# A change to a kernel

A Trainium2 kernel in raw Bass. Each change is traced through the code before it is run; then its result is given, and at the end why.

## The inputs

From the reference program:

~~~python
D_MODEL = 1024
BATCH = 1
SEQ = 512
DEPTH = 1
HEAD_DIM = 64
ROPE_DIM = HEAD_DIM // 4
ROPE_THETA = 500000.0
DIFF_HEADS = 4
DIFF_V_DIM = 2 * HEAD_DIM
NSA_HEADS = 8
NSA_KV_HEADS = 2
NSA_GROUP = NSA_HEADS // NSA_KV_HEADS
N_BRANCH = 3
CMP_BLOCK = 32
CMP_STRIDE = 16
CMP_HIDDEN = 4 * HEAD_DIM
SEL_BLOCK = 64
SEL_TOP_N = 16
WINDOW = 512
D_FF = 2816
Q_BLOCK = 128
SEL_Q_CHUNK = 64
MIX_WIDTH = DIFF_HEADS * DIFF_V_DIM + NSA_HEADS * HEAD_DIM
IN_SIZES = (DIFF_HEADS * 2 * HEAD_DIM, DIFF_HEADS * 2 * HEAD_DIM, DIFF_HEADS * DIFF_V_DIM,
            NSA_HEADS * HEAD_DIM) + (NSA_KV_HEADS * HEAD_DIM,) * 6 + (NSA_HEADS * N_BRANCH,)
IN_WIDTH = sum(IN_SIZES)
EPS = 1e-6
NEG_INF = -1e30
FORCE_SCORE = 1e9
DEPTH_2 = 2
N_MEM = 256
MIX_WIDTH_2 = D_MODEL
MEM_HEADS = 4
MEM_WIDTH = MEM_HEADS * HEAD_DIM
MAIN_WIDTH = MIX_WIDTH_2 - MEM_WIDTH
SB_HEADS = MAIN_WIDTH // HEAD_DIM
CONV_WIDTH = 3
D_FF_2 = -(-8 * D_MODEL // (3 * 256)) * 256
N_A_LAYERS = DEPTH_2 // 2
def setup_inputs(seed=0):
    out = dict(first_inputs(seed))
    for name, value in second_inputs(seed + 1).items():
        if name != "x":
            out[name + "_2"] = value
    return out
def setup_inputs(seed=0):
    import zlib
    import numpy as np
    out = dict(_drawn_inputs(seed))
    spreads = {}
    factors = {'lambda_k1': 8.0,
     'lambda_q2': 8.0,
     'cmp_pe_k': 8.0,
     'mix_norm_2': 3.147,
     'kv_norm_2': 37.273,
     'ffn_norm_2': 4.401,
     'mem_norm_2': 8.0,
     'final_norm_2': 8.23}
    for name, (base, spread) in spreads.items():
        noise = np.random.default_rng([zlib.crc32(name.encode()), seed]).standard_normal(out[name].shape)
        drawn = base * np.exp(spread * noise) if base else spread * noise
        out[name] = jnp.asarray(drawn.astype(out[name].dtype))
    for name, factor in factors.items():
        out[name] = (out[name] * factor).astype(out[name].dtype)
    return out
~~~

## The kernel

This version passes the check below. Parts that the changes do not touch are left out, as marked.

~~~python
from contextlib import ExitStack
import numpy as np
import concourse.bass as bass
from concourse import mybir
P = 128
S = 512
NT = S // P
D = 1024
KC = D // P
FF = 2816
FC = FF // P
M = 256
DH = 64
# ... lines 14 to 16 left out
NCMP = 31
NG = 2
LAMBDA_INIT = 0.2
QSCALE = DH ** -0.5
RING = 4
LOADS = RING // 2
PARTS = [("gu0", 2 * FC), ("down0", FC), ("mem0", 4),
         ("proj1", 31), ("out1", 8), ("gu1", 2 * FC), ("down1", FC), ("mem1", 4),
# ... lines 25 to 28 left out
for _name, _n in PARTS:
    U0[_name] = _u
    _u += _n
NUNITS = _u
NLOAD = -(-NUNITS // RING) * RING
GAINS = ["mem", "ff1_pre", "ff1_post", "mix_pre", "mix_post", "ff2_pre", "ff2_post",
         "mixA", "ffnA", "kv", "mixB", "ffnB", "final"]
GCOL = {g: KC * i for i, g in enumerate(GAINS)}
C_SUB = KC * len(GAINS)
C_LAM = C_SUB + 1
C_PE = C_LAM + 4
# ... lines 40 to 46 stand in the diff
NORMS = [("ff1_pre", KC), ("mem", 0), ("ff1_post", KC), ("mix_pre", KC),
         ("sub0", 1), ("sub1", 1), ("sub2", 1), ("sub3", 1), ("mix_post", KC), ("ff2_pre", KC),
         ("ff2_post", KC), ("mixA", KC), ("ffnA", KC), ("mixB", KC), ("ffnB", KC), ("final", KC)]
NIDX, SQ0, ADD0 = {}, {}, {}
_q = _a = 0
for _i, (_name, _n) in enumerate(NORMS):
    NIDX[_name], SQ0[_name], ADD0[_name] = _i, _q, _a
    _q += _n
    _a += max(_n - 1, 0)
PROJ = {
    "mem0": [("mk", 0), ("mk", 1), ("mv", 0), ("mv", 1)],
    "proj1": ([("kc", 0), ("vc", 0)] + [("dv", j) for j in range(4)] + [("vs", 0), ("vw", 0), ("gl", 0)]
              + [x for j in range(4) for x in (("dk", j), ("w1k", j))] + [("ks", 0), ("kw", 0), ("dq", 0), ("dq", 1), ("w1v", 0), ("dq", 2), ("w1v", 1), ("dq", 3), ("w1v", 2),
                 ("nq", 0), ("w1v", 3), ("nq", 1), ("nq", 2), ("nq", 3)]),
    "mem1": [("mk", 2), ("mk", 3), ("mv", 2), ("mv", 3)],
# ... lines 62 to 69 left out
    if part not in MEM_BESIDE or slot < 4:
# ... lines 71 to 81 left out
TURNED = ("mv", "dv", "vs", "vw", "gl", "sv")
ROTARY = ("dk", "ks", "kw", "dq", "nq")
JOBS = {}
_t = _f = _tf = _rf = 0
for _part, _units in PROJ.items():
    JOBS[_part] = []
    _n = 0
    for _u, (_kind, _j) in enumerate(_units):
        _x = dict(kind=_kind, j=_j, u=U0[_part] + _u)
        if not _kind.startswith("w1"):
            _x.update(n=_n, t=_t, **bank_of(_part, _n, _t))
            _n += 1
            _t += 1
        if _kind in TURNED:
            _tf += 1
            _x.update(f=_f, c=_tf)
            _f += 1
        elif _kind in ROTARY:
            _rf += 1
            _x.update(f=_f, c=_rf)
            _f += 1
# ... lines 103 to 108 stand in the diff
def attention_quads(part):
    out = []
    if part == "mix1":
        for c in range(4):
            out.append(dict(kind="diff", half=0, blocks=NT, first=True, last=True, end=True,
                            members=[dict(chunk=c, tile=i, blocks=i + 1) for i in range(NT - 1, -1, -1)]))
        for i in TILE_ORDER:
            for half in range(2):
                for b, kind in enumerate(("sel", "cmp", "win")):
                    nb = 1 if kind == "cmp" else i + 1
# ... lines 119 to 144 left out
def number_quads():
    plans, s, q, e, o = {}, 0, 0, 0, 0
    for part in ("mix1", "mixA", "mixB"):
# ... lines 148 to 160 left out
EVENTS = {part: attention_events(qs) for part, qs in ATT.items()}
QUADS = [x for part in ("mix1", "mixA", "mixB") for x in ATT[part]]
SUB_AT = 6
TILE_END = {t: n for n, t in enumerate(t for t, x in enumerate(ATT["mix1"]) if x["end"] and t >= 4)}
# ... lines 165 to 169 left out
SIDE = {"ff1": 2, "proj1": 2, "ff2": 2, "projA": 2, "ffnA": 2, "projB": 2, "kv": 2, "ffnB": 2}
SSQ_AT = {"ff1": 3, "proj1": 3, "ff2": 3, "projA": 3, "ffnA": 3, "projB": 3, "ffnB": 3}
# ... lines 172 to 175 left out
def program(nc, xT, memT, wstream, small, consts, constsb, out):
# ... lines 177 to 179 left out
    with ctx:
        def sb(name, shape, dt=F):
            return ctx.enter_context(nc.sbuf_tensor(name, shape, dt))
        def sem(name):
            return ctx.enter_context(nc.semaphore(name))
# ... lines 185 to 187 left out
        W = sb("WORK", [P, FC, S])
        RAW = sb("RAW", [P, RING, D])
        WH = sb("WH", [P, RING, KC, P], R)
        WL = sb("WL", [P, RING, KC, P], R)
# ... lines 192 to 195 left out
        SQ = sb("SQ", [P, 2, S])
        TMP = sb("TMP", [P, 2, S])
# ... lines 198 to 201 left out
        PT = sb("PT", [P, 2, S])
        CST = sb("CST", [P, NCONST])
        CSB = sb("CSB", [P, NCONSTB], BF)
# ... lines 205 to 210 left out
        GATE = sb("GATE", [P, NT, 24])
        LAM = sb("LAM", [P, 8])
        HID = sb("HID", [P, 2, 2, 2 * NCMP])
# ... lines 214 to 217 left out
        LT = sb("LT", [P, 2, S])
        PS = ctx.enter_context(nc.psum_tensor("PS", [P, 8, S], F))
        Q = W
        V_DIFF = W[:, 14:18, :]
        V_SEL = W[:, 18, :].rearrange("p (t c) -> p t c", t=NT)
        V_WIN = W[:, 19, :].rearrange("p (t c) -> p t c", t=NT)
        V_SB = W[:, 14:20, :].rearrange("p a b -> p (a b)").rearrange("p (t c) -> p t c", t=NT)
        ASLOT = [PB[:, 2, :], PB[:, 3, :], W[:, 20, :], W[:, 21, :]]
        LSLOT = [PB[:, 0, :], PB[:, 1, :], LT[:, 0, :], LT[:, 1, :]]
        ESLOT = [PT[:, 0, :], PT[:, 1, :], TMP[:, 0, :], TMP[:, 1, :]]
        PSLOT = [PB[:, m, :] for m in range(4)] + [W[:, 20, :], W[:, 21, :], Y0[:, :], ACC[:, :]]
        Z = W[:, 16:20, :].rearrange("p a b -> p (a b)").rearrange("p (t c) -> p t c", t=2)[:, :, 0:S + 2]
        BH = HH[:, :, :].rearrange("p a b -> p (a b)")[:, 0:16 * 2 * NCMP].rearrange("p (l n) -> p l n", l=16)
# ... lines 231 to 237 stand in the diff
        MEM_ACC = W[:, 8, 0:M]
        MEM_V = [W[:, 5, j * M:(j + 1) * M] for j in range(2)]
        YC = {k: W[:, 11 + k, :] for k in (1, 2, 3)}
        CSB_IN = W[:, 8:10, :].rearrange("p a b -> p (a b)")[:, 0:NCONSTB]
        IDB = CSB[:, B_ID:B_ID + P]
        def split_x(stage, k, cols=S):
            if stage.startswith("mem"):
                c, r = 4 + k // 2, slice((k % 2) * M, (k % 2 + 1) * M)
                return XH[:, c, r], XL[:, c, r]
            return XH[:, k, 0:cols], XL[:, k, 0:cols]
# ... lines 248 to 269 left out
        xn_ready = sem("xn_ready")
        x_ready = sem("x_ready")
        g_scaled = sem("g_scaled")
        silu_done = sem("silu_done")
        gu_free = sem("gu_free")
        h_ready = sem("h_ready")
        hk_hi = sem("hk_hi")
        hk_ready = sem("hk_ready")
        last_hi, last_ready = sem("last_hi"), sem("last_ready")
        y_done = sem("y_done")
        y0_done = sem("y0_done")
# ... lines 281 to 286 stand in the diff
        nmax_ready = sem("nmax_ready")
        exp_done = sem("exp_done")
        p_ready = sem("p_ready")
        tr_done = sem("tr_done")
        pt_ready = sem("pt_ready")
        pv_done = sem("pv_done")
        o_taken = sem("o_taken")
        dve_chain = sem("dve_chain")
        lam_prod, lam_sum, lam_exp = sem("lam_prod"), sem("lam_sum"), sem("lam_exp")
        eps_set = sem("eps_set")
        stacked = sem("stacked")
# ... lines 298 to 312 left out
        SBSTEPS = [(2 * c + r, j) for c in range(6) for j in range(NT - 1, -1, -1) for r in range(2)]
        def y_wait(eng, part, k):
            if part.startswith("out"):
                eng.wait_ge(unit_done, U0[part] + k + 1)
            elif k < KC - 1:
                eng.wait_ge(y_done, (KC - 1) * int(part[-1]) + k + 1)
            else:
                eng.wait_ge(unit_done, U0[part] + FC)
        def x_wait(eng, part, k):
            own = X_ON_DVE[part]
            a = sum(len(X_ON_DVE[p]) for p in POSTS[:POSTS.index(part)])
            if k in own:
                eng.wait_ge(xd_ready, a + own.index(k) + 1)
            else:
                eng.wait_ge(xp_ready, KC * POSTS.index(part) - a + k + 1 - sum(n < k for n in own))
        def mem_piece(k):
# ... lines 329 to 336 stand in the diff
            def load_x(j):
                sp.dma_start(X[:, 2 * j:2 * j + 2, :].rearrange("p a b -> p (a b)"),
                             xT[:, 2 * j * S:(2 * j + 2) * S]).then_inc(x_in[j], 16)
            sp.dma_start(SM[:, :], small).then_inc(small_in, 16)
            sp.dma_start(RAW[:, 0, :], wstream[0][:, 0:D]).then_inc(first_in, 16)
            load_x(0)
            sp.dma_start(RAW[:, 1, :], wstream[0][:, D:2 * D]).then_inc(loaded[0], 16)
            load_x(1)
            load_x(2)
            load_x(3)
            sp.dma_start(CST[:, :], consts).then_inc(consts_in, 16)
# ... lines 348 to 362 left out
        def _(pool):
# ... lines 364 to 381 left out
            def update_x(part, units=()):
                units = list(units)
                for k in range(KC):
# ... lines 385 to 387 left out
                    pool.tensor_tensor(X[:, k, :], X[:, k, :], TMP[:, k % 2, :],
# ... lines 389 to 415 left out
        def _(act):
# ... lines 417 to 435 left out
            def squares(name, src, n, ready=None, after=None):
                for k in range(n):
# ... lines 438 to 441 left out
                    act.activation(SQ[:, k % 2, :], src(k), ACT.Square).then_inc(sq_ready, 1)
# ... lines 443 to 522 left out
            def gate_up(l):
                u0 = U0[f"gu{l}"]
                def step(f, slot, i=None):
# ... lines 526 to 532 left out
                    act.activation(SQ[:, slot, :], TMP[:, slot, :], ACT.Silu).then_inc(silu_done, 1)
# ... lines 534 to 569 left out
            def exps(y):
                for j in range(2 if y["kind"] == "diff" else 1):
                    s, n, q = y["s"] + j, y["n"], y["p"] // 4
                    act.wait_ge(nmax_ready, s + 1)
                    if j:
                        dst = TMP[:, y["m"] % 2, 0:n]
# ... lines 576 to 599 left out
            def attention(part):
                events, turns = EVENTS[part]
                for k in range(len(events) + 3):
                    for x, b in turns.get(k, ()):
                        store(x, b)
                    if k < len(events):
                        for y in events[k]["members"]:
                            exps(y)
                        if part == "mix1" and events[k]["last"]:
# ... lines 609 to 614 left out
            def finish_heads(t):
                h = t - SUB_AT
                if 0 <= h < 4:
                    act.wait_ge(o_taken, h + 1)
                    if h:
                        act.wait_ge(ssq_done, NIDX[f"sub{h - 1}"] + 1)
                    squares(f"sub{h}", lambda k: W[:, h, :], 1)
                if 0 <= h - 2 < 4:
                    act.wait_ge(sub_ready, h - 1)
                    act.activation(XH[:, h - 2, :], W[:, h - 2, :], ACT.Copy).then_inc(xh_ready, 1)
                if 0 <= h - 1 < 4:
                    rstd(f"sub{h - 1}", 1, 7)
# ... lines 627 to 633 stand in the diff
                if x["kind"] == "mv":
                    dst, src = MV[:, j // 2, :, (j % 2) * P:(j % 2 + 1) * P], src[:, 0:2, :]
                elif x["kind"] == "dv":
                    dst = V_DIFF[:, :, j * P:(j + 1) * P]
                elif x["kind"] == "vs":
                    dst = V_SEL
                elif x["kind"] == "vw":
                    dst = V_WIN
                elif x["kind"] == "sv":
                    dst = V_SB[:, :, j * P:(j + 1) * P]
# ... lines 644 to 649 stand in the diff
                               ACT.Copy).then_inc(b_hi, 1)
            def gelu(kv):
                act.wait_ge(hid_turned, kv + 1)
                src = PS[:, 7, 0:P].rearrange("p (h n) -> p h n", h=2)[:, :, 0:2 * NCMP]
                act.activation(HID[:, kv, :, :], src, ACT.Gelu_apprx_tanh).then_inc(hid_ready, 1)
            def raw_hidden():
                act.activation(Y0[0:2 * NCMP, 0:256], PS[0:2 * NCMP, 6, 0:256], ACT.Copy).then_inc(hid_raw, 1)
            def sb_exp_ln(t):
                e = ESLOT[t % 4][:, 0:S - SBSTEPS[t][1] * P]
                act.wait_ge(sb_clip, t + 1)
# ... lines 660 to 662 left out
            def project(part):
                jobs = JOBS[part]
                for n, x in enumerate(jobs):
                    if n == len(jobs) - 1:
                        next_input(part, False)
                    if part == "kv" and n == len(jobs) - 1:
                        turn(jobs[n - 2])
# ... lines 670 to 672 left out
                    if n == len(jobs) - 1:
                        next_input(part, True)
                    round_unit(x["u"] + RING)
                    if n >= 2 and jobs[n - 2]["kind"] in TURNED and not (part == "kv" and n == len(jobs) - 1):
                        turn(jobs[n - 2])
                    if x["kind"] == "vc":
                        act.wait_ge(taken, x["t"] + 1)
                        for kv in range(2):
                            for g in range(NG):
                                for par in range(2):
# ... lines 683 to 688 stand in the diff
                        raw_hidden()
                    if x["kind"] == "kw":
                        round_b(1)
                    if (x["kind"], x["j"]) in HID_TURN:
                        gelu(HID_TURN.index((x["kind"], x["j"])))
                    k = mem_event(part, x.get("slot"))
                    if k is not None:
                        mem_step(MEM_BESIDE[part], k)
                for x in jobs[-2:]:
                    if x["kind"] in TURNED:
# ... lines 699 to 728 left out
            act.activation(SUMS[:, :, :].rearrange("p a b -> p (a b)"), CST[:, K_NEG:K_NEG + 2 * P],
# ... lines 730 to 736 left out
            project("proj1")
# ... lines 738 to 741 left out
            attention("mix1")
            split_tile(NT - 1)
# ... lines 744 to 784 left out
        def _(pe):
# ... lines 786 to 791 left out
            def features(u, bank, stage, cols=S, first=False, i=None, release=False):
                have(u, i)
                for k in range(KC):
                    if first:
                        pe.wait_ge(xn_ready, KC * XN[stage] + k + 1)
                    mm = three(PS[:, bank, 0:cols], WH[:, u % RING, k, :], WL[:, u % RING, k, :],
                               *split_x(stage, k, cols), k == 0, k == KC - 1)
                    if release and k < KC - 1:
                        mm.then_inc(xh_used, 1)
                mm.then_inc(unit_done, 1)
            def side_by_side(units, stage, alone=0, join=0):
                steps = [(k, units[0]) for k in range(alone)] + [(k, x) for x in units[1:] for k in range(alone)]
                steps += [(k, x) for k in range(alone, KC) for x in units]
                for n, (k, (u, bank)) in enumerate(steps):
# ... lines 806 to 811 left out
                    if k == 0 and join and (u, bank) == units[1]:
                        pe.wait_ge(taken, join)
                    if (u, bank) == units[0]:
                        pe.wait_ge(xn_ready, KC * XN[stage] + k + 1)
                    mm = three(PS[:, bank, :], WH[:, u % RING, k, :], WL[:, u % RING, k, :],
                               *split_x(stage, k), k == 0, k == KC - 1)
                    if k == KC - 1:
                        mm.then_inc(unit_done, 1)
            def mem_units(part, norm):
# ... lines 821 to 824 left out
                for j, x in enumerate(JOBS[part]):
# ... lines 826 to 831 left out
                    else:
                        pe.wait_ge(taken, JOBS[part][0]["t"] + 1)
                    for k in range(KC):
                        mm = three(PS[:, 1 + j % 3, 0:M], WH[:, u % RING, k, :],
# ... lines 836 to 840 left out
                    mm.then_inc(unit_done, 1)
            def ssq(name, bank):
                if name.startswith("sub"):
                    pe.wait_ge(sq_ready, SQ0[name] + 1)
                    src = SQ[:, 0, :]
# ... lines 846 to 869 left out
            def down(l):
                u0 = U0[f"down{l}"]
                def step(k, order=range(KC), i=None):
# ... lines 873 to 876 left out
                    for c in order:
                        if k == 0 and c == 0:
                            pe.wait_ge(gu_free, FC * (l + 1))
                        mm = three(PS[:, c, :], WH[:, u % RING, c, :], WL[:, u % RING, c, :],
                                   HH[:, k % 2, :], HL[:, k % 2, :], k == 0, False)
                    mm.then_inc(unit_done, 1)
# ... lines 883 to 891 left out
                for c in range(KC + LAG_C):
                    for k, bank in ((FC - 2, c), (FC - 1, c - LAG_C)):
# ... lines 894 to 901 left out
                                pe.wait_ge(hk_ready, (FC - 1) * (l + 1))
                            hi, lo = HH[:, k % 2, :], HL[:, k % 2, :]
                        mm = three(PS[:, bank, :], WH[:, (u0 + k) % RING, bank, :],
                                   WL[:, (u0 + k) % RING, bank, :], hi, lo, False, k == FC - 1)
                        if bank == KC - 1:
                            mm.then_inc(unit_done, 1)
                        elif k == FC - 1:
                            mm.then_inc(y_done, 1)
            def flip(x):
                f = x["f"]
# ... lines 912 to 925 stand in the diff
                have(u)
                if t == 0:
                    pe.wait_ge(b_ready, kv + 1)
                    if kv:
                        pe.wait_ge(hid_raw, 1)
                    else:
                        pe.wait_ge(rstd_ready, NIDX["mix_pre"] + 1)
                for n in range(4):
                    l = 4 * t + n
                    o = PS[0:2 * NCMP, 6, 0:256]
# ... lines 936 to 939 left out
                    mm = pe.matmul(o, BH[:, l, :], wl, start=False, stop=l == 15)
                mm.then_inc(unit_done, 1)
            def hidden_turned(kv):
                pe.wait_ge(hid_raw, kv + 1)
                for hc in range(2):
                    mm = pe.transpose(PS[:, 7, hc * DH:hc * DH + 2 * NCMP],
                                      Y0[0:2 * NCMP, hc * P:(hc + 1) * P], IDF[0:2 * NCMP, 0:2 * NCMP])
                mm.then_inc(hid_turned, 1)
            def sb_scores(t):
                h, j = SBSTEPS[t]
                if t == SB_AHEAD:
                    pe.wait_ge(turned, FLIPS[max(FLIPS) - 2]["c"])
                if t >= SBANKS:
                    pe.wait_ge(sb_a, (t | 1) - SBANKS + 1)
                r = slice(DH * (h % 2), DH * (h % 2) + DH)
# ... lines 955 to 959 left out
            def sb_tail(t):
# ... lines 961 to 964 left out
                for n in range(NT - j):
                    col, width, m = n * P, w - n * P, SUMS[:, 1 if n == 0 else 0, :]
                    for part in (XH, XL):
                        mm = pe.matmul(bank[:, col:w], m, part[:, (t - 2 * n) % 8, sb_cols(t - 2 * n, width)], start=False,
                                       stop=n == NT - j - 1 and part is XL, skip_group_check=True)
                mm.then_inc(sb_tri, 1)
            def sb_values(t):
# ... lines 972 to 975 left out
                if h % 2 == 0 and j == NT - 1 and c >= 2:
                    pe.wait_ge(sb_o, c - 1)
                r = slice(DH * (h % 2), DH * (h % 2) + DH)
                pe.matmul(PS[r, 6 + c % 2, j * P:S], V_SB[:, j, h * DH:(h + 1) * DH], ASLOT[t % 4][:, 0:w],
                          start=j == NT - 1, stop=j == 0, skip_group_check=True).then_inc(sb_pv, 1)
# ... lines 981 to 985 left out
            def project(part, stage, norm=None):
                jobs = JOBS[part]
                side = SIDE.get(stage, 1)
                mem = JOBS[MEM_BY[part]] if part in MEM_BY else None
                if side > 1:
                    if jobs[0]["free"] > 0:
                        pe.wait_ge(taken, jobs[0]["free"])
                    join = mem[3]["t"] + 1 if mem else max(jobs[1]["free"], 0)
                    side_by_side([(x["u"], x["bank"]) for x in jobs[:side]], stage,
# ... lines 995 to 998 left out
                for i, x in enumerate(jobs):
# ... lines 1000 to 1003 left out
                    else:
                        if x["free"] > 0:
                            pe.wait_ge(taken, x["free"])
                        if x["after"]:
                            pe.wait_ge(exp_done, ATT[MEM_BESIDE[part]][-1]["members"][-1]["s"] + 1)
                        if x["bank"] >= 6:
                            pe.wait_ge(o_taken, ATT["mixB"][-1]["o"] + 1)
                        if part == "kv" and i == len(jobs) - 1:
                            pe.wait_ge(taken, jobs[i - 2]["t"] + 1)
                            for t in range(0, SB_AHEAD, 2):
                                sb_pair(t)
                        features(x["u"], x["bank"], stage, first=x["n"] == 0,
# ... lines 1016 to 1022 stand in the diff
                    k = mem_event(part, x.get("slot"))
                    if k is not None:
# ... lines 1025 to 1036 stand in the diff
                if y["kind"] == "diff":
                    pair_scores(y)
                else:
                    two_scores(part, ys)
            def two_scores(part, ys):
                kind, n, s = ys[0]["kind"], ys[0]["n"], ys[0]["s"]
                if kind == "mem":
                    pe.wait_ge(exp_done, s)
                elif s >= 4:
                    pe.wait_ge(exp_done, s - 2)
                for y in ys:
                    c, i = y["chunk"], y["tile"]
                    r = slice(DH * y["side"], DH * y["side"] + DH)
# ... lines 1050 to 1057 left out
                    mm = pe.matmul(PS[:, score_bank(y), 0:n], Q[r, c, i * P:(i + 1) * P], k, start=True,
                                   stop=kind == "mem")
                    if kind == "mem":
                        mm.then_inc(qk_done, 1)
                if kind == "mem":
                    return
                for y in ys:
                    i = y["tile"]
                    if kind == "cmp":
                        mm = pe.matmul(PS[:, y["s"] % 4, 0:n], IDB, CSB[:, B_CMP + 32 * i:B_CMP + 32 * i + n],
                                       start=False, stop=True)
                    else:
                        mm = pe.matmul(PS[:, y["s"] % 4, n - P:n], IDB, CSB[:, B_CAUSAL:B_CAUSAL + P],
                                       start=False, stop=True)
                    mm.then_inc(qk_done, 1)
            def pair_scores(y):
# ... lines 1074 to 1076 left out
                for m in range(2):
                    r = slice(DH * m, DH * m + DH)
# ... lines 1079 to 1083 left out
            def transposes(x, b):
# ... lines 1085 to 1087 left out
                for y in x["members"]:
# ... lines 1089 to 1095 left out
                    mm = pe.transpose(PS[0:kp, 4 + e % 2, n * P:(n + 1) * P], src[:, b * P:b * P + kp], IDF)
                mm.then_inc(tr_done, 1)
            def values(part, x, b):
# ... lines 1099 to 1114 left out
                for g in range(2):
                    f, w = slice(g * DH, (g + 1) * DH), S // 2
# ... lines 1117 to 1123 left out
                    else:
                        v = MV[:, 0 if part == "mixA" else 1, b, (c - 6) * P + g * DH:(c - 6) * P + (g + 1) * DH]
                    mm = pe.matmul(o, v, PT[0:kp, e % 2, g * w:(g + 1) * w], start=start, stop=stop,
                                   skip_group_check=True)
                mm.then_inc(pv_done, 1)
            def attention(part):
                events, turns = EVENTS[part]
                for k in range(len(events) + 4):
# ... lines 1132 to 1137 left out
                    if part == "mix1" and k < len(events) and events[k]["last"] and 1 <= events[k]["t"] - SUB_AT <= 4:
# ... lines 1139 to 1151 left out
            def output(part, stage):
                order = OUT_ORDER[part]
                for units in ((0, 1), (2,), (3,), (4,), (5,), (6,), (7,)):
                    for j in units:
                        have(U0[part] + j)
                    for n, k in enumerate(order):
# ... lines 1158 to 1160 left out
                        for j in units:
                            u = U0[part] + j
                            mm = three(PS[:, j, :], WH[:, u % RING, k, :], WL[:, u % RING, k, :],
                                       XH[:, k, :], XL[:, k, :], n == 0, n == KC - 1)
                            if n == KC - 1:
                                mm.then_inc(unit_done, 1)
                            elif part != "out1" and j == KC - 1:
                                mm.then_inc(xh_used, 1)
# ... lines 1169 to 1171 left out
            project("proj1", "proj1", "mix_pre")
            w2 = SM[:, C_W2:C_W2 + 256].rearrange("p (v h d) -> p v h d", v=2, h=2)
            pe.wait_ge(hid_ready, 2)
            for g in range(NG):
                n = slice(g * NCMP, (g + 1) * NCMP)
                for hc in range(2):
                    pe.matmul(PS[g * DH:(g + 1) * DH, 6, 0:NCMP], w2[:, 0, hc, :], HID[:, 0, hc, n],
                              start=hc == 0, stop=hc == 1)
            for g in range(NG):
                n = slice(g * NCMP, (g + 1) * NCMP)
                for hc in range(2):
                    mm = pe.matmul(PS[0:NCMP, 7, g * DH:(g + 1) * DH], HID[:, 1, hc, n], w2[:, 1, hc, :],
                                   start=hc == 0, stop=hc == 1)
            mm.then_inc(cmp_done, 1)
            pe.wait_ge(turned, FLIPS[JOBS["proj1"][8]["f"]]["c"])
            pe.wait_ge(masks_ready, 1)
            attention("mix1")
# ... lines 1189 to 1201 left out
            for t in range(SB_AHEAD, n + LAG_V, 2):
# ... lines 1203 to 1210 left out
                if t == LAG_V:
                    pe.wait_ge(turned, FLIPS[max(FLIPS)]["c"])
# ... lines 1213 to 1221 left out
        def _(dve):
            chained = [0]
            def chain(ins):
                chained[0] += 1
                ins.then_inc(dve_chain, 1)
                dve.wait_ge(dve_chain, chained[0])
            def low(stage, name, k, src):
                dve.wait_ge(xh_ready, KC * XN[stage] + k + 1)
                hi, lo = split_x(stage, k)
                dve.scalar_tensor_tensor(lo, src, gain(name, k), hi.bitcast(F),
                                         ALU.mult, ALU.subtract).then_inc(xn_ready, 1)
            def add_squares(name, chunks=range(1, KC)):
                for k in chunks:
# ... lines 1235 to 1237 left out
                    dve.tensor_tensor(ACC[:, :], SQ[:, 0, :] if k == 1 else ACC[:, :],
                                      SQ[:, k % 2, :], ALU.add).then_inc(sq_added, 1)
# ... lines 1240 to 1244 left out
            def gate_up(l):
                u0 = U0[f"gu{l}"]
                dve.wait_ge(rstd_ready, NIDX[PRE[l]] + 1)
                def step(f, i=None):
# ... lines 1249 to 1253 left out
                    dve.tensor_tensor(TMP[:, s, :], RSTD[:, :], PS[:, 2 * s, :], ALU.mult).then_inc(g_scaled, 1)
                    dve.wait_ge(unit_done, u + 1)
                    dve.tensor_tensor(Y0[:, :], RSTD[:, :], PS[:, 2 * s + 1, :], ALU.mult).then_inc(gu_free, 1)
                    dve.wait_ge(gu_free, n)
                    dve.wait_ge(silu_done, n)
                    dve.tensor_tensor(h, SQ[:, s, :], Y0[:, :], ALU.mult).then_inc(h_ready, 1)
# ... lines 1260 to 1269 left out
            def down(l):
# ... lines 1271 to 1287 left out
                if l == 0:
                    dve.wait_ge(mem_sq, 1)
                    chain(dve.tensor_tensor(MEM_SQ[:, 0:4 * M], MEM_SQ[:, 0:4 * M], MEM_SQ[:, 4 * M:8 * M], ALU.add))
                    chain(dve.tensor_tensor(MEM_SQ[:, 0:2 * M], MEM_SQ[:, 0:2 * M], MEM_SQ[:, 2 * M:4 * M], ALU.add))
                    dve.tensor_tensor(MEM_ACC, MEM_SQ[:, 0:M], MEM_SQ[:, M:2 * M], ALU.add).then_inc(mem_sum, 1)
            def post(name, part, stage, nxt, mem=None):
# ... lines 1294 to 1298 left out
                for k in range(KC + 2):
                    if k < KC:
# ... lines 1301 to 1308 left out
                        dve.scalar_tensor_tensor(TMP[:, k % 2, :], y, gain(name, k),
                                                 RSTD[:, :], ALU.mult, ALU.mult).then_inc(y_scaled, 1)
                        if k in X_ON_DVE[part]:
                            dve.wait_ge(y_scaled, n + k + 1)
                            dve.tensor_tensor(X[:, k, :], X[:, k, :], TMP[:, k % 2, :],
# ... lines 1314 to 1319 left out
            def take_mem(x, j):
                dve.wait_ge(rstd_ready, NIDX["mem"] + 1)
                dve.wait_ge(unit_done, x["u"] + 1)
                dst = MK[:, x["j"] // 2, x["j"] % 2, :] if x["kind"] == "mk" else MEM_V[x["j"] % 2]
                dve.tensor_tensor(dst, RSTDM[:, :], PS[:, 1 + j % 3, 0:M],
                                  ALU.mult).then_inc(taken, 1)
# ... lines 1326 to 1329 left out
                        dve.tensor_tensor(X[:, k, :], X[:, k, :], PS[:, k, :], ALU.add).then_inc(x_ready, 1)
                    if k >= 1 and stage:
                        low(stage, nxt, k - 1, X[:, k - 1, :])
                    elif k >= 2:
                        add_squares(nxt, chunks=(k - 1,))
                if stage:
                    add_squares(nxt)
            def rope(x):
                f = x["f"]
                dst = W[:, {"dq": 0, "nq": 4, "dk": 8, "ks": 12, "kw": 13}[x["kind"]] + x["j"], :]
                if x["c"] >= 2:
# ... lines 1341 to 1348 stand in the diff
                if kv:
                    dve.wait_ge(b_ready, 1)
                for l in range(16):
                    src = PB[:, 2 * kv:2 * kv + 2, 2 * l:2 * l + 16 * (NCMP - 1) + 1:16]
                    dve.tensor_scalar(BT[:, 2 * NCMP * l:2 * NCMP * (l + 1)].rearrange("p (g c) -> p g c", g=NG), src,
                                      SM[:, C_PE + 16 * kv + l:C_PE + 16 * kv + l + 1], None,
                                      ALU.add).then_inc(b_tmp, 1)
            def low_b(kv):
                dve.wait_ge(b_hi, kv + 1)
                dve.tensor_tensor(HL[:, :, :].rearrange("p a b -> p (a b)")[:, 0:32 * NCMP], BT,
                                  HH[:, :, :].rearrange("p a b -> p (a b)")[:, 0:32 * NCMP].bitcast(F),
                                  ALU.subtract).then_inc(b_ready, 1)
            def conv_take(x, bank):
                c, rs = x["j"], RSTD[:, :]
                dst = {"cg": W[:, 12 + c % 2, :], "cu": TMP[:, 0, :], "cb": TMP[:, 1, :]}[x["kind"]]
                dve.tensor_tensor(dst, rs, bank, ALU.mult).then_inc(taken, 1)
            def conv(x):
# ... lines 1366 to 1368 left out
                if x["kind"] == "cu":
                    dve.wait_ge(taken, x["t"] + 1)
                    chain(dve.tensor_tensor(z[:, 2:S + 2], W[:, 12 + c % 2, :], TMP[:, 0, :], ALU.mult))
                    chain(dve.tensor_scalar(TMP[:, 0, :], z[:, 0:S], w[0], None, ALU.mult))
                    chain(dve.scalar_tensor_tensor(TMP[:, 1, :], z[:, 1:S + 1], w[1], TMP[:, 0, :],
                                                   ALU.mult, ALU.add))
                    chain(dve.scalar_tensor_tensor(TMP[:, 0, :], z[:, 2:S + 2], w[2], TMP[:, 1, :],
                                                   ALU.mult, ALU.add))
                elif x["kind"] == "cb":
                    dve.wait_ge(taken, x["t"] + 1)
                    dve.tensor_tensor(W[:, c, :], TMP[:, 0, :], TMP[:, 1, :], ALU.mult).then_inc(conv_done, 1)
# ... lines 1380 to 1426 left out
            def project(part, norm):
                dve.wait_ge(rstd_ready, NIDX[norm] + 1)
                jobs = JOBS[part]
                rs = RSTD[:, :]
                for i, x in enumerate(jobs + [dict(kind="end")]):
                    kind, j = x["kind"], x.get("j")
                    last = i == len(jobs) - 1
                    if last:
                        next_input(part, False)
                    if last and part == "kv":
                        for t in range(SB_AHEAD):
                            sb_step(t)
                    if "t" in x:
# ... lines 1440 to 1448 stand in the diff
                            dve.scalar_tensor_tensor(SQ[:, x["f"] % 2, :], bank, QSCALE, rs,
                                                     ALU.mult, ALU.mult).then_inc(taken, 1)
                        elif "f" in x:
                            dve.tensor_tensor(SQ[:, x["f"] % 2, :], rs, bank, ALU.mult).then_inc(taken, 1)
                        elif kind in ("qa", "qb"):
                            dve.scalar_tensor_tensor(W[:, j + (6 if kind == "qa" else 0), :], bank, QSCALE, rs,
                                                     ALU.mult, ALU.mult).then_inc(taken, 1)
                        else:
                            dst = {"kc": lambda: W[:, 20, :],
                                   "vc": lambda: W[:, 21, :], "sk": lambda: W[:, 8 + j, :]}[kind]()
                            dve.tensor_tensor(dst, rs, bank, ALU.mult).then_inc(taken, 1)
# ... lines 1460 to 1468 left out
                    prev = jobs[i - 1] if i else x
                    if prev["kind"] in ROTARY:
                        dve.wait_ge(taken, prev["t"] + 1)
# ... lines 1472 to 1486 left out
            def scales(ys):
                s = ys[0]["s"]
                dve.wait_ge(exp_done, s + 2)
                chain(dve.reciprocal(REC[:, s:s + 2], RSUM[:, s:s + 2]))
                for y in ys:
                    scale(y)
            def scale(y):
                s, n = y["s"], y["n"]
                p = PSLOT[4 * (y["p"] // 4 % 2) + y["m"]][:, 0:n]
                if y["kind"] == "diff":
                    p1 = TMP[:, y["m"] % 2, 0:n]
                    chain(dve.tensor_scalar(p1, p1, REC[:, s + 1:s + 2], LAM[:, 6:7], ALU.mult, ALU.mult))
                    dve.scalar_tensor_tensor(p, p, REC[:, s:s + 1], p1, ALU.mult,
                                             ALU.add).then_inc(p_ready, 1)
                    return
                if y["kind"] == "mem":
                    dve.tensor_scalar(p, p, REC[:, s:s + 1], None, ALU.mult).then_inc(p_ready, 1)
                else:
                    dve.tensor_scalar(p, p, REC[:, s:s + 1], GATE[:, y["tile"], y["gate"]:y["gate"] + 1],
                                      ALU.mult, ALU.mult).then_inc(p_ready, 1)
# ... lines 1507 to 1548 left out
            def finish_heads(t):
                h = t - SUB_AT - 3
                if 0 <= h < 4:
                    low_o("out1", (h,))
                h = t - SUB_AT - 2
                if 0 <= h < 4:
                    dve.wait_ge(rstd_ready, NIDX[f"sub{h}"] + 1)
                    chain(dve.scalar_tensor_tensor(W[:, h, :], W[:, h, :], SM[:, C_SUB:C_SUB + 1], RSTD[:, :],
                                                   ALU.mult, ALU.mult))
                    dve.tensor_scalar(W[:, h, :], W[:, h, :], 1.0 - LAMBDA_INIT, None,
                                      ALU.mult).then_inc(sub_ready, 1)
# ... lines 1560 to 1565 stand in the diff
            for name in ("ff1_post", "ff2_post"):
                g = SM[:, GCOL[name]:GCOL[name] + KC]
                chain(dve.tensor_scalar(g, g, 0.5, None, ALU.mult))
            for k in range(KC):
                low("ff1", "ff1_pre", k, X[:, k, :])
            add_squares("ff1_pre")
            dve.wait_ge(consts_in, 32)
            dve.tensor_copy(CSB[:, :], CSB_IN).then_inc(masks_ready, 1)
            dve.wait_ge(masks_ready, 1)
            dve.wait_ge(lam_exp, 1)
            chain(dve.tensor_tensor(LAM[:, 4:5], LAM[:, 3:4], LAM[:, 2:3], ALU.subtract))
            chain(dve.tensor_scalar(LAM[:, 6:7], LAM[:, 4:5], LAMBDA_INIT, None, ALU.subtract))
            gate_up(0)
            down(0)
            post("ff1_post", "down0", "proj1", "mix_pre", "mem0")
            project("proj1", "mix_pre")
            dve.wait_ge(turned, FLIPS[JOBS["proj1"][8]["f"]]["c"])
            g0 = GATE[:, :, :].rearrange("p t (h b) -> p t h b", b=3)[:, :, :, 0]
            chain(dve.tensor_tensor(g0, g0, CST[:, K_ROW:K_ROW + 32].rearrange("p (t h) -> p t h", t=NT),
                                    ALU.mult))
            attention("mix1")
            low_tile(NT - 1)
# ... lines 1588 to 1591 left out
            for s in range(2):
                chain(dve.memset(Z[:, s, 0:2], 0.0))
# ... lines 1594 to 1609 left out
            for k in range(KC):
                dve.scalar_tensor_tensor(W[:, k, :], X[:, k, :], gain("final", k), RSTD[:, :],
                                         ALU.mult, ALU.mult).then_inc(out_ready, 1)
# ... lines 1613 to 1615 left out
MEM_BY = {"proj1": "mem0", "projA": "mem1"}
# ... lines 1617 to 1620 left out
    return w.reshape(w.shape[0] // P, P, KC, P)
def gate_up_units(g, u):
    return np.stack([column_units(g), column_units(u)], axis=1).reshape(2 * FC, P, KC, P)
def compress_units(w):
    return w.reshape(4, 4, P, 2, P).transpose(0, 2, 1, 3, 4).reshape(4, P, 8, P)
def per_feature(g):
    return g.reshape(-1, P).T
def make_constants():
    c = np.zeros((P, NCONST), np.float32)
    r = np.arange(P)
    c[:, K_ONE:K_ONE + P] = 1.0
# ... lines 1632 to 1649 stand in the diff
    b[:, B_ID:B_ID + P] = np.eye(P)
    b[:, B_CAUSAL:B_CAUSAL + P] = np.where(r[None, :] <= r[:, None], 0.0, NEG)
    b[:, B_STRICT:B_STRICT + P] = np.where(r[:, None] < r[None, :], 0.0, NEG)
    end = 16 * np.arange(32) + 31
    for t in range(NT):
        b[:, B_CMP + 32 * t:B_CMP + 32 * t + 32] = np.where(end[None, :] <= (P * t + r)[:, None], 0.0, NEG)
    return c, b
def kernel(**inputs):
    import concourse.bacc as bacc
    from concourse.bass_utils import run_bass_kernel_spmd
    a = {k: np.asarray(v) for k, v in inputs.items()}
    w_in = a["w_in"][0]
    pair = np.concatenate([np.r_[DH * c:DH * (c + 1), DH * (c + 4):DH * (c + 5)] for c in range(4)])
    dq, dk, dv, nq = w_in[:, 0:512], w_in[:, 512:1024], w_in[:, 1024:1536], w_in[:, 1536:2048][:, pair]
    kc, vc, ks, vs, kw, vw = (w_in[:, 2048 + P * i:2048 + P * (i + 1)] for i in range(6))
    gl = np.concatenate([w_in[:, 2816:2840], np.zeros((D, P - 24), np.float32)], axis=1)
    blocks = {"kc": kc, "vc": vc, "dv": dv, "vs": vs, "vw": vw, "gl": gl, "dk": dk, "ks": ks, "kw": kw,
              "dq": dq, "nq": nq}
    blocks = {k: column_units(v) for k, v in blocks.items()}
    blocks["w1k"], blocks["w1v"] = compress_units(a["cmp_k_w1"][0]), compress_units(a["cmp_v_w1"][0])
    proj1 = np.stack([blocks[k][j] for k, j in PROJ["proj1"]])
    w_out = a["w_out"][0]
    w_out = np.concatenate([w_out[0:512], w_out[512:1024][pair]], axis=0)
    ain = a["a_in_2"][0]
    gate_b, gate_c, conv_u, qm = (ain[:, 0:768], ain[:, 768:1536], ain[:, 1536:2304], ain[:, 2304:2560])
    proj_a = np.stack([gate_c.reshape(D, 6, P), conv_u.reshape(D, 6, P), gate_b.reshape(D, 6, P)],
                      axis=2).reshape(D, 18 * P)
    proj_a = np.concatenate([qm, proj_a], axis=1)
    proj_b = a["b_in_2"][0]
    proj_b = np.concatenate([proj_b[:, 6 * P:], proj_b[:, :6 * P]], axis=1)
    parts = [gate_up_units(a["ff1_w_gate"][0], a["ff1_w_up"][0]), row_units(a["ff1_w_down"][0]),
             column_units(a["w_mem_kv_2"][0]), proj1, column_units(w_out),
# ... lines 1682 to 1687 left out
             np.zeros((NLOAD - NUNITS, P, KC, P), np.float32)]
    stream = np.concatenate([p.reshape(-1, P, D) for p in parts], axis=0)
    stream = stream.reshape(NLOAD // 2, 2, P, D).transpose(0, 2, 1, 3).reshape(NLOAD // 2, P, 2 * D)
    def col(v):
        return np.concatenate([v, np.zeros(P - v.shape[0], np.float32)])[:, None]
# ... lines 1693 to 1700 left out
    small += [a[n][0].reshape(2, P, DH).transpose(1, 0, 2).reshape(P, P) for n in ("cmp_k_w2", "cmp_v_w2")]
    small += [a["conv_w_2"][0].reshape(3, 6, P).transpose(2, 1, 0).reshape(P, 18)]
    small = np.concatenate(small, axis=1)
# ... lines 1704 to 1709 left out
    arrays = {k: np.ascontiguousarray(v) for k, v in arrays.items()}
    nc = bacc.Bacc("TRN2", target_bir_lowering=False, num_devices=1)
    args = [nc.dram_tensor(k, v.shape, mybir.dt.from_np(v.dtype), kind="ExternalInput").ap()
            for k, v in arrays.items()]
# ... lines 1714 to 1716 left out
    y = np.asarray(r.results[0]["outT"])
    return np.ascontiguousarray(y.transpose(2, 1, 0).reshape(1, S, D))
~~~

## The check

Each version is built for the chip and then run in the instruction-level simulator with its race detector on. The run must end, and the outputs must be finite and agree with the reference within bounds. A version can fail by a data race, a semaphore race, a deadlock, NaN or inf, wrong values, a read of memory that it has not written, or a refusal by the build. The simulator fills memory that was never written with NaN and refuses most reads of bytes that still belong to an earlier tile. The race detector takes semaphore waits and drains, with what follows from them, as order. Queue order serves between TensorE's matmuls and transposes, except in the row-tile case below; on another engine it does not order a compute instruction's write after an earlier compute instruction's read, whatever the distance. It also counts as data races, when nothing orders them, two engines on one PSUM bank and 32-partition quadrant, reads included; two matmuls from different row tiles of one tiling mode into one bank and quadrant; and two Pool instructions in which different Q7 cores both read or both write the same 16 partitions, the cores being counted from each operand's start partition. A wait on an engine's compute instruction covers its earlier compute instructions. Most reads of SBUF or PSUM bytes last written under another tensor's name are refused, padding included.

## Change 1, to the kernel above

~~~diff
--- before.py
+++ after.py
@@ -40,7 +40,7 @@
 C_W2 = C_PE + 32
 C_CONV = C_W2 + 256
 NSMALL = C_CONV + 18
-K_ONE, K_NEG, K_TRI, K_ID, K_PERM, K_MASK, K_COS, K_SIN, K_ROW = 0, 128, 256, 384, 512, 640, 768, 1280, 1792
+K_ONE, K_NEG, K_TRI, K_ID, K_COS, K_SIN, K_ROW = 0, 128, 256, 384, 512, 1024, 1536
 NCONST = K_ROW + 32
 B_ID, B_CAUSAL, B_STRICT, B_CMP = 0, 128, 256, 384
 NCONSTB = B_CMP + NT * 32
@@ -103,6 +103,8 @@
         JOBS[_part].append(_x)
 TAKEN = {p: max(x["t"] for x in v if "t" in x) + 1 for p, v in JOBS.items()}
 FLIPS = {x["f"]: x for v in JOBS.values() for x in v if "f" in x}
+for _f, _x in FLIPS.items():
+    _x["clear"] = max([FLIPS[g]["c"] for g in range(_f % 2, _f, 2) if FLIPS[g]["kind"] in TURNED], default=0)
 XN = {n: i for i, n in enumerate(
     ["ff1", "mem0", "proj1", "out1", "ff2", "mem1", "projA", "outA", "ffnA", "projB", "kv", "outB", "ffnB"])}
 XU = {n: i for i, n in enumerate(["mixA", "ffnA", "mixB", "ffnB"])}
@@ -231,7 +233,7 @@
         BL = HL[:, :, :].rearrange("p a b -> p (a b)")[:, 0:16 * 2 * NCMP].rearrange("p (l n) -> p l n", l=16)
         BT = PT[:, :, :].rearrange("p a b -> p (a b)")[:, 0:16 * 2 * NCMP]
         ONES, NEGS, TRI = CST[:, K_ONE:K_ONE + P], CST[:, K_NEG:K_NEG + P], CST[:, K_TRI:K_TRI + P]
-        IDF, PERM = CST[:, K_ID:K_ID + P], CST[:, K_PERM:K_PERM + P]
+        IDF = CST[:, K_ID:K_ID + P]
         COS, SIN = CST[:, K_COS:K_COS + S], CST[:, K_SIN:K_SIN + S]
         MEM_IN = W[:, 0:4, :].rearrange("p a b -> p (a b)")
         MEM_SQ = W[:, 4:8, :].rearrange("p a b -> p (a b)")
@@ -281,6 +283,7 @@
         y_scaled = sem("y_scaled")
         taken = sem("taken")
         flipped = sem("flipped")
+        rotated = [sem(f"rotated{i}") for i in range(2)]
         turned = sem("turned")
         roped = sem("roped")
         qk_done = sem("qk_done")
@@ -329,8 +332,6 @@
             return MEM_IN[:, k * M:(k + 1) * M]
         def flip_bank(x):
             return x["bank"] if x["kind"] == "sv" and x["j"] >= 4 else 4 + x["f"] % 2
-        def flip_wait(eng, f):
-            eng.wait_ge(turned if FLIPS[f]["kind"] in TURNED else roped, FLIPS[f]["c"])
         block = ctx.enter_context(nc.Block())
         @block.sync
         def _(sp):
@@ -627,7 +628,7 @@
                 if t - 3 in TILE_END:
                     split_tile(TILE_END[t - 3])
             def turn(x):
-                act.wait_ge(flipped, x["f"] + 1)
+                act.wait_ge(flipped, x["c"])
                 src = PS[:, flip_bank(x), :].rearrange("p (t c) -> p t c", t=NT)
                 j = x["j"]
                 func = ACT.Copy
@@ -644,6 +645,12 @@
                 else:
                     dst, src, func = GATE[:, :, :], src[:, :, 0:24], ACT.Sigmoid
                 act.activation(dst, src, func).then_inc(turned, 1)
+            def rotate(x):
+                act.wait_ge(taken, x["t"] + 1)
+                for a in (0, DH):
+                    for b in (0, 8):
+                        act.dma_start(LT[a + b:a + b + 8, x["c"] % 2, :],
+                                      SQ[a + 8 - b:a + 16 - b, x["f"] % 2, :]).then_inc(rotated[x["c"] % 2], 16)
             def round_b(kv):
                 act.wait_ge(b_tmp, 16 * (kv + 1))
                 act.activation(HH[:, :, :].rearrange("p a b -> p (a b)")[:, 0:32 * NCMP], BT,
@@ -683,6 +690,8 @@
                                     act.dma_start(PB[par * DH:(par + 1) * DH, 2 * kv + g, 0:S - 1],
                                                   W[g * DH:(g + 1) * DH, 20 + kv, par:par + S - 1]
                                                   ).then_inc(stacked, 16)
+                    if x["kind"] in ROTARY:
+                        rotate(x)
                     if x["kind"] == "vs":
                         round_b(0)
                     if x["kind"] == "ks" or (x["kind"], x["j"]) == ("nq", 1):
@@ -912,14 +921,11 @@
                 pe.wait_ge(taken, x["t"] + 1)
                 if x["kind"] == "sv" and x["j"] < 2:
                     pe.wait_ge(pt_ready, ATT["mixB"][-1]["e"] + ATT["mixB"][-1]["blocks"])
-                if f >= 2:
-                    flip_wait(pe, f - 2)
-                if x["kind"] in ROTARY:
-                    mm = pe.matmul(PS[:, flip_bank(x), :], PERM, SQ[:, f % 2, :], start=True, stop=True)
-                else:
-                    turned_in = MEM_V[x["j"] % 2] if x["kind"] == "mv" else SQ[:, f % 2, :]
-                    for t in range(2 if x["kind"] == "mv" else NT):
-                        mm = pe.transpose(PS[:, flip_bank(x), t * P:(t + 1) * P], turned_in[:, t * P:(t + 1) * P], IDF)
+                if x["clear"]:
+                    pe.wait_ge(turned, x["clear"])
+                turned_in = MEM_V[x["j"] % 2] if x["kind"] == "mv" else SQ[:, f % 2, :]
+                for t in range(2 if x["kind"] == "mv" else NT):
+                    mm = pe.transpose(PS[:, flip_bank(x), t * P:(t + 1) * P], turned_in[:, t * P:(t + 1) * P], IDF)
                 mm.then_inc(flipped, 1)
             def compress(x):
                 kv, t, u = int(x["kind"] == "w1v"), x["j"], x["u"]
@@ -1016,7 +1022,7 @@
                                  release=part in XH_USERS and i == len(jobs) - 1)
                     if i == SSQ_AT.get(stage, 1) - 1 and norm:
                         ssq(norm, 7)
-                    if i >= 1 and "f" in jobs[i - 1]:
+                    if i >= 1 and jobs[i - 1]["kind"] in TURNED:
                         flip(jobs[i - 1])
                     if (x["kind"], x["j"]) in HID_TURN:
                         hidden_turned(HID_TURN.index((x["kind"], x["j"])))
@@ -1025,12 +1031,15 @@
                         if k == 0:
                             pe.wait_ge(taken, jobs[3]["t"] + 1)
                         mem_step(MEM_BESIDE[part], k)
-                if "f" in jobs[-1] and part != "kv":
+                if jobs[-1]["kind"] in TURNED and part != "kv":
                     flip(jobs[-1])
             def scores(part, ys):
                 y = ys[0]
                 if part == "mix1" and y["s"] == 0:
                     pe.wait_ge(roped, 10)
+                    pe.wait_ge(taken, TAKEN["proj1"] - 1)
+                if part == "mix1" and y["s"] == 2:
+                    pe.wait_ge(taken, TAKEN["proj1"])
                 if y["p"] == 4 * 4:
                     pe.wait_ge(roped, 14)
                     pe.wait_ge(cmp_taken, 2)
@@ -1341,8 +1350,8 @@
                     dve.wait_ge(roped, x["c"] - 1)
                 dve.tensor_tensor(TMP[:, 0, :], SQ[:, f % 2, :], COS, ALU.mult).then_inc(dve_chain, 1)
                 chained[0] += 1
-                dve.wait_ge(flipped, f + 1)
-                chain(dve.tensor_tensor(TMP[:, 1, :], SIN, PS[:, 4 + f % 2, :], ALU.mult))
+                dve.wait_ge(rotated[x["c"] % 2], 64 * ((x["c"] + 1) // 2))
+                chain(dve.tensor_tensor(TMP[:, 1, :], SIN, LT[:, x["c"] % 2, :], ALU.mult))
                 dve.tensor_tensor(dst, TMP[:, 0, :], TMP[:, 1, :], ALU.add).then_inc(roped, 1)
             def build_b(kv):
                 dve.wait_ge(stacked, 16 * 8)
@@ -1440,9 +1449,8 @@
                         dve.wait_ge(unit_done, x["u"] + 1)
                         bank = PS[:, x["bank"], :]
                         if "f" in x and x["f"] >= 2:
-                            if FLIPS[x["f"] - 2]["kind"] in ROTARY:
-                                dve.wait_ge(roped, FLIPS[x["f"] - 2]["c"])
-                            dve.wait_ge(flipped, x["f"] - 1)
+                            past = FLIPS[x["f"] - 2]
+                            dve.wait_ge(roped if past["kind"] in ROTARY else flipped, past["c"])
                         if kind in ("cg", "cu", "cb"):
                             conv_take(x, bank)
                         elif kind in ("dq", "nq"):
@@ -1560,6 +1568,7 @@
                 if t - 4 in TILE_END:
                     low_tile(TILE_END[t - 4])
             dve.memset(EPSB[:, :], EPS).then_inc(eps_set, 1)
+            chain(dve.memset(LT[:, :, :], 0.0))
             dve.wait_ge(small_in, 16)
             dve.tensor_tensor(LAM[:, 0:2], SM[:, C_LAM:C_LAM + 2], SM[:, C_LAM + 2:C_LAM + 4],
                               ALU.mult).then_inc(lam_prod, 1)
@@ -1632,18 +1641,13 @@
     c[:, K_NEG:K_NEG + P] = -1.0
     c[:, K_TRI:K_TRI + P] = -(r[:, None] >= r[None, :]).astype(np.float32)
     c[:, K_ID:K_ID + P] = np.eye(P, dtype=np.float32)
-    for b in (0, DH):
-        for n in range(8):
-            c[b + n + 8, K_PERM + b + n] = -1.0
-            c[b + n, K_PERM + b + n + 8] = 1.0
-    c[:, K_MASK:K_MASK + P] = (r[:, None] < r[None, :])
     pos = np.arange(S, dtype=np.float32)
     inv = np.float32(500000.0) ** (-np.arange(0, 16, 2, dtype=np.float32) / np.float32(16))
     ang = (pos[None, :] * inv[:, None]).astype(np.float32)
     c[:, K_COS:K_COS + S] = 1.0
     for b in (0, 8, DH, DH + 8):
         c[b:b + 8, K_COS:K_COS + S] = np.cos(ang)
-        c[b:b + 8, K_SIN:K_SIN + S] = np.sin(ang)
+        c[b:b + 8, K_SIN:K_SIN + S] = np.sin(ang) if b % DH else -np.sin(ang)
     tok = r[:, None] + P * np.arange(NT)[None, :]
     c[:, K_ROW:K_ROW + 32] = np.repeat((tok >= 31), 8, axis=1)
     b = np.zeros((P, NCONSTB), np.float32)
~~~

### Trace

1. The hunks in order:
- Constants: PERM and MASK leave CST; COS 512, SIN 1024, ROW 1536, NCONST 1568.
- FLIPS gains `clear`. The PERM view and `flip_wait` go. Two semaphores `rotated[0..1]` arrive.
- `turn` waits `flipped >= x["c"]`.
- New ACT `rotate`: four DMAs from SQ to LT, called for each rotary job.
- PE `flip` serves turned kinds only; its call sites are filtered.
- `scores` gains two `taken` waits.
- `rope` reads LT instead of banks 4/5. The DVE take waits use `past["c"]`.
- DVE memsets LT at the start. Host tables: SIN is negated for b = 0 and 64.

2. CST layout. COS 512..1023, SIN 1024..1535, ROW 1536..1567, so NCONST = 1568 fits exactly. `CST[:, K_NEG:K_NEG + 2 * P]` still spans NEG and TRI, since 128 and 256 did not move. No printed line names K_PERM or K_MASK after the change. The left-out lines cannot be searched for them.

3. Numbering. mv0, mv1 have f = 0, 1 and c = 1, 2. Then dv0-3 have f 2..5, c 3..6; vs f 6, c 7; vw f 7, c 8; gl f 8, c 9. Rotary: dk0-3 f 9..12, c 1..4; ks 13/5; kw 14/6; dq0-3 f 15..18, c 7..10; nq0-3 f 19..22, c 11..14. For rotary jobs, c = f - 8 without a gap. Later, mem1's mv take f 23, 24 and c 10, 11.

4. Does `flipped` still agree with its waits? PE now increments only for turned kinds, in job order, which is c order. `turn(gl)` waits 9, the ninth flip. Take of dk0 (f 9, past vw) waits `flipped >= 8`; take of dk1 (past gl) waits 9. Take of dv0 (past mv0) waits 1, as before. Every printed user of the semaphore has been recounted.

5. `clear`. f 2: g = 0, c 1. f 8: latest even turned is 6, c 7. f 23: odd turned ones are 1, 3, 5, 7, giving 8; f 24 gives 9. f 25 (sv) gives 10, which is f - 2 as in the old code. Rotary jobs no longer write or read banks 4/5, so dropping `roped` from that wait loses no bank order. For sv j >= 4 the flip bank is the job's own bank, and the waits still name f - 2.

6. Values. For a = 0, b = 0: `LT[0:8] <- SQ[8:16]`; for b = 8: `LT[8:16] <- SQ[0:8]`; for a = 64 likewise. The old matrix gave -x[n+8] for the first eight and +x[n] for the next. SIN now carries the minus at b % 64 == 0. The product is the same.

7. Are the other 96 rows of LT NaN? `tensor_tensor(TMP[:, 1, :], SIN, LT[...])` reads all 128 partitions, and NaN times zero would stay NaN. `chain(dve.memset(LT[:, :, :], 0.0))` writes both halves first, under the same name. The other printed use is LSLOT, consumed in mixB, long after. `chain` raises its own counter, so later chain values shift with it.

8. First rotary, dk0, c 1. DVE writes SQ[1] and increments `taken`; ACT waits `taken >= t+1`, then issues four DMAs on rotated[1], 64 in all. The LT memset precedes that `taken` and was waited for, so memset against DMA is ordered. `rope` waits 64 * 1 = 64, the full count. SQ source and LT destination are disjoint.

9. Middle trip, c 3 on rotated[1]: wait 64 * 2 = 128. The Trainium skill's DMA page warns that two DMAs in flight on one semaphore can fill each other's counts. Can c 3 be issued before c 1 landed? Its rotate needs `taken` of f 11, whose take waits `roped >= 1`, and rope 1 follows the wait for 64. Inside one group only the full 64 is used. c 2 lies on rotated[0], wait 64 * (3 // 2) = 64. Last, c 14: 64 * (15 // 2) = 448, seven groups of even c. The counts are exact.

10. Slot reuse. LT[c%2] is rewritten at c + 2, after `roped >= c`, and that add follows the chained read of LT. SQ[f%2] is rewritten by take f + 2 after `roped >= c`, whose rope waited for the DMA that reads SQ. For the end: ACT's `squares("sub0", ...)` writes SQ[:, 0] after `o_taken`, a DVE increment later than rope(nq3), which waited 448. The DMA reads are therefore ordered before it.

11. Could ACT and DVE lock? ACT at dk0 waits taken(dk0); DVE needs PE unit dk0 and flipped 8. PE flips vw after gl's features, with `turned >= 6`, and turn(dv3) was issued at n = 7. gl's flip needs turned 7, issued at n = 8. Weights for dk0 were rounded four jobs earlier. DVE ropes a job one iteration after taking it, and ACT's rotate needs only the take. For ks, rotate precedes `raw_hidden()`, and taken(ks) needs PE ks and roped 3; PE waits hid_raw later. For kw, rotate precedes `round_b(1)`; its build_b call lies in left-out lines, but the kw take depends on neither b_hi nor b_tmp. No cycle appears in the printed lines.

12. Removed PE waits. Each rotary flip waited `taken` of its job, the last one `taken` of nq3. What now protects banks 0..3 at mix1? PE's `project` keeps `pe.wait_ge(taken, x["free"])`. `scores` at s = 0 adds TAKEN - 1 (through nq2), at s = 2 adds TAKEN (nq3). Diff scores take two banks per s step, 0/1 then 2/3. proj1 has 23 non-w1 jobs, so nq3 has n = 22; bank 2 if banks go round in four. `bank_of` is left out, so that is not confirmed.

13. Banks 6/7 without those waits: kv 1 compress waits hid_raw 1. hidden_turned(1) waits hid_raw 2, issued by ACT behind gelu(0) provided the first HID_TURN job precedes nq1, which is unseen. The w2 matmuls wait hid_ready 2. First mix1 transposes into 4/5 follow `turned >= 9`.

14. TMP at mix1: ACT `exps` writes TMP while rope(nq3) might use it? It waits `nmax_ready`, raised by DVE behind its whole project, so it is ordered. Q rows: dk and dq need roped 10, and nq is read after roped 14 at p == 16.

15. Operand legality: DMA SBUF to SBUF from ACT, fp32 both sides, eight partitions in dim 0, plain copy; DMA has no start-partition quadrant rule here. rope's two inputs both start at partition 0.

16. Weighing: the riskiest new access is the DMA read of SQ and write of LT under parity semaphores; `dve.wait_ge(roped if past["kind"] in ROTARY else flipped, past["c"])` closes it. What remains is nq3's unseen bank and any unseen use of a removed name. The forecast is that this version passes.

Verdict before the run: it passes the check (chance of passing: 86 in 100).

### Result

The version passed the check. It also gave the right result on a Trainium2 chip.

## Why change 1 passed

A near version failed with a data race:

~~~text
PsumBankConflict: PSUM bank conflict (core 0): DVE READ(PS) and the earlier PE WRITE(PS) both use PSUM bank 2, partitions 0-31, and nothing orders them: the earlier instruction is PE instruction #2382 and engine DVE is only synchronized with PE instructions through #2369.
Prior Instruction I-4567 :  PE Matmult out=[dt.float32@PS_set+1024:[[4096, 128], [1, 384]]] in=[dt.float32@WORK_set+4096:[[11264, 64], [1, 384]], dt.float32@WORK_set+256:[[11264, 64], [1, 128]]] start_tensor_calc=True stop_tensor_calc=False tile_size=(64, 128) tile_position=(0, 0) 
[cut]
~~~

From that version to this one:

~~~diff
--- before.py
+++ after.py
@@ -1038,4 +1038,7 @@
                 if part == "mix1" and y["s"] == 0:
                     pe.wait_ge(roped, 10)
+                    pe.wait_ge(taken, TAKEN["proj1"] - 1)
+                if part == "mix1" and y["s"] == 2:
+                    pe.wait_ge(taken, TAKEN["proj1"])
                 if y["p"] == 4 * 4:
                     pe.wait_ge(roped, 14)
~~~

The change takes rotary units out of `flip`, and with them `pe.wait_ge(taken, x["t"] + 1)`, whose last trip held PE until DVE had taken nq3. Nothing else printed holds the first scores behind the take of nq3. The new lines wait for 26 at `y["s"] == 0` and for 27 at `y["s"] == 2`.

The near version differs by exactly these waits. Its message names a PE matmul at PS+1024, which is bank 2, 384 columns wide, reading WORK+4096 (dk0) and WORK+256 (columns 256 on of dq0). That is the diff score of tile 2, the second member, with s = 2. The DVE read is not printed; it is likely the nq3 take, with 22 mod 4 = 2 if banks go round in four. `pe.wait_ge(roped, 10)` covers only up to dq3, and roped 14 comes at `y["p"] == 4 * 4`.

The deciding rule is the check's, also on the PSUM page: two engines on one bank and quadrant must be ordered, reads included. The near version on a chip: not run.

The trace in hindsight. The forecast was right. Step 12 decided it: it listed the `taken` waits lost with the rotary flips and matched both new waits to banks 0/1 and 2/3. Step 16 named the LT and SQ transfers as the riskiest access, while the near version failed at the place of step 12. Step 12 left nq3's bank open because `bank_of` is not printed; the message's bank 2 makes it likely. Steps 2, 11, 13 and 14 rested partly on left-out lines: other uses of the removed names, the `build_b` call, `HID_TURN`, and where `nmax_ready` is raised. The pass settles these for the checker. The rotary exchange through LT also gave the right result on the chip.

To carry over. When a change removes PE work that ran after each projection unit, list the `taken` waits that went with it, and check that the next phase's first write to each PSUM bank still waits for that bank's last VectorE read.
